# A change to a kernel

A Trainium2 kernel in raw Bass. Each change is traced through the code before it is run; then its result is given, and at the end why.

## The inputs

From the reference program:

~~~python
D_MODEL = 1024
BATCH = 1
SEQ = 2048
DEPTH = 1
CTX_LEN = 256
GRID_W = 64
W_LRU = D_MODEL // 2
W_POOL = D_MODEL // 4
W_CONF = D_MODEL // 4
W_MIX = W_LRU + W_POOL + W_CONF
LRU_HEADS = 8
LRU_HD = W_LRU // LRU_HEADS
LRU_CONV = 4
LRU_C = 8.0
POOL_WINDOWS = (2, 4, 8, 16)
POOL_GROUPS = len(POOL_WINDOWS)
POOL_GD = W_POOL // POOL_GROUPS
CONF_K = 31
IN_WIDTHS = (W_LRU, W_LRU, W_POOL, W_POOL, W_CONF, W_CONF, W_CONF)
N_IN = sum(IN_WIDTHS)
IN_SPLITS = tuple(int(v) for v in np.cumsum(IN_WIDTHS)[:-1])
EPS = 1e-6
LN_EPS = 1e-5
kernel_name = "hybrid_lru_pool_conformer_dit"
~~~

The reference program's inputs, by name, type and shape:

~~~text
x: float32 [1, 2048, 1024]
c: float32 [1, 1024]
ctx: float32 [1, 256, 1024]
c_ctx: float32 [1024]
w_mod: float32 [1, 1024, 3072]
b_mod: float32 [1, 3072]
g_pre: float32 [1, 1024]
w_in: float32 [1, 1024, 2304]
lru_conv_w: float32 [1, 4, 512]
lru_conv_b: float32 [1, 512]
lru_wa: float32 [1, 2, 8, 64, 64]
lru_ba: float32 [1, 2, 512]
lru_wx: float32 [1, 2, 8, 64, 64]
lru_bx: float32 [1, 2, 512]
lru_lambda: float32 [1, 2, 512]
pool_w: float32 [1, 4, 64, 64]
pool_scale: float32 [1, 256]
conf_dw: float32 [1, 31, 256]
conf_dw_b: float32 [1, 256]
conf_ln_g: float32 [1, 256]
conf_ln_b: float32 [1, 256]
conf_pw: float32 [1, 256, 256]
w_out: float32 [1, 1024, 1024]
g_post: float32 [1, 1024]
~~~

## The kernel

This version passes the check below. Parts that the changes do not touch are left out, as marked.

~~~python
import concourse.bass as bass
from concourse import mybir
from contextlib import ExitStack
P = 128
D = 1024
SEQ = 2048
CTX = 256
KD = D // P
CH = 512
NCH = SEQ // CH
TPC = CH // P
NT_IN = 18
V_LRU, G_LRU, V_POOL, G_POOL, V_CONF, GG_CONF, G_CONF = 0, 4, 8, 10, 12, 14, 16
# ... lines 14 to 62 stand in the diff
    ACT = mybir.ActivationFunctionType
    ALU = mybir.AluOpType
    es = ExitStack()
    with es:
        base = (nc.sbuf_base + 31) // 32 * 32
        end = nc.sbuf_usable_end
        def at(name, shape, off, dt=f32):
            return nc.alloc_sbuf_tensor_at(name, shape, dt, offset=off)
# ... lines 71 to 73 left out
            def take(self, name, shape, dt=f32):
                t = at(name, shape, self.off, dt)
                n = 4
                for v in shape[1:]:
                    n *= v
                self.off += (n + 31) // 32 * 32
                assert self.off <= self.limit, (name, self.off, self.limit)
                return t
        fixed = Area(base, end)
        x0 = fixed.off
        xTh = fixed.take("xTh", [P, KD, SEQ], f32r)
        xTl = fixed.take("xTl", [P, KD, SEQ], f32r)
# ... lines 86 to 102 stand in the diff
        fbuf = a2.take("fbuf", [P, 4, CH])
        ident = a2.take("ident", [P, P])
        mrow = a2.take("mrow", [2, 2 * D])
        a3 = Area(r0, end)
# ... lines 107 to 111 left out
        Ib = a3.take("Ib", [P, 2, CH])
        Ab = a3.take("Ab", [P, 2, CH])
        Qb = a3.take("Qb", [P, 2, CH])
# ... lines 115 to 122 stand in the diff
        lr = a4.take("lr", [P, 2, 2, CH])
        lsh = a4.take("lsh", [P, 2, CH], f32r)
        lsl = a4.take("lsl", [P, 2, CH], f32r)
        ly = a4.take("ly", [P, 2, CH])
# ... lines 127 to 131 left out
        pdh = a4.take("pdh", [P, CH], f32r)
        pdl = a4.take("pdl", [P, CH], f32r)
        py = a4.take("py", [P, CH])
# ... lines 135 to 144 stand in the diff
        z1 = a5.off
        zh = a5.take("zh", [P, 2, KD, CH], f32r)
        zl = a5.take("zl", [P, 2, KD, CH], f32r)
        zsize = 4 * KD * CH
        wg = [at("wg0", [P, KD, CH], z1 + zsize), at("wg1", [P, KD, CH], z1 + 3 * zsize)]
        ab = Area(w0, r0)
# ... lines 151 to 157 stand in the diff
        sqj = a6.take("sqj", [P, D])
        gbc = a6.take("gbc", [P, D])
# ... lines 160 to 174 left out
        def par_col(name, i=0, n=1):
            return prm[:, PAR[name] + i:PAR[name] + i + n]
        bank = [es.enter_context(nc.psum_tensor(f"bank{i}", [P, CH], f32)) for i in range(8)]
        pu = bank[0:2]
# ... lines 179 to 182 left out
        lmu, lvar, lpo, pmb = bank[2], bank[3], bank[4:6], bank[6:8]
        ob = [bank[2:4], bank[4:6], bank[6:8]]
        gob = bank[0:2]
        def sem(name):
            return es.enter_context(nc.semaphore(name))
        s_par, s_id, s_posc = sem("params_in"), sem("ident_ready"), sem("poscol_in")
        s_wm = [sem(f"wmod_in{m}") for m in range(8)]
        s_mrow, s_modT = sem("mod_rows"), sem("mod_turned")
        s_cs, s_mod, s_sc, s_kl = sem("silu_c"), sem("mod_psum"), sem("scales_ready"), sem("lru_consts")
        s_xin = [sem(f"x_in{g}") for g in range(NCH + 1)]
        s_pr, s_pad, s_pcd = sem("posrow_in"), sem("posrow_added"), sem("poscol_added")
        s_sqh, s_ssum, s_el = sem("squares_half"), sem("square_sums"), sem("exp_lam")
# ... lines 195 to 201 stand in the diff
        s_v, s_cv = [sem(f"v_in{b}") for b in range(2)], sem("convolved")
# ... lines 203 to 210 stand in the diff
        s_la, s_mu, s_zc, s_lsq, s_var = sem("ln_in"), sem("ln_mean"), sem("ln_centred"), sem("ln_squares"), sem("ln_var")
        s_lsd, s_lzn, s_lsi, s_lhi, s_llo = sem("ln_root"), sem("ln_normed"), sem("ln_silu"), sem("ln_hi"), sem("ln_lo")
        s_lpw, s_lye, s_lys = sem("conf_product"), sem("conf_y"), sem("conf_y_stored")
        s_pa = sem("pair_sums")
        s_pvi, s_psm, s_pd, s_pdh, s_pdl = sem("pool_in"), sem("pool_sums"), sem("pool_diff"), sem("pool_hi"), sem("pool_lo")
# ... lines 216 to 230 left out
        def group_cols(g):
            return (c3, c3 + CTX) if g == 0 else ((g - 1) * CH, g * CH)
        def rows(g, i, k0, k1):
            if g == 0:
# ... lines 235 to 240 stand in the diff
            return ap.rearrange("p (k j) -> p k j", j=P)
        def early_w(t):
            if t < 2:
                return wh[:, t], wl[:, t]
# ... lines 245 to 255 stand in the diff
            return (None, None) if s == 0 else (s - 1, NCH - s)
        def xc_piece(c):
            return xc[:, 0:CTX] if c is None or c == "ctx" else xc[:, CTX + c * CH:CTX + (c + 1) * CH]
# ... lines 259 to 287 left out
        def _(sp):
            sp.dma_start(prm[:], par).then_inc(s_par, 16)
            def load_rows(g):
                src = ctx if g == 0 else x[(g - 1) * CH:g * CH, :]
                for i in range(GROUPS[g][1]):
                    sp.dma_start(rows(g, i, 0, KD), src[i * P:(i + 1) * P, :].rearrange("p (k j) -> p k j", j=P)).then_inc(s_xin[g], 16)
            def load_pos(g):
                if g >= 2:
# ... lines 296 to 304 stand in the diff
            for m in range(8):
                sp.dma_start(wm[:, m], w_mod[m]).then_inc(s_wm[m], 16)
# ... lines 307 to 320 left out
            load_w(3)
            load_rows(4)
# ... lines 323 to 344 stand in the diff
                    sp.wait_ge(s_zl, n - 2)
                if c == 0 and k == 4:
                    sp.wait_ge(s_pys, 32)
# ... lines 348 to 359 left out
            for kind, n in TAIL:
# ... lines 361 to 375 left out
                    load_item(n + 3)
                if kind == "item" and n == 0:
# ... lines 378 to 385 stand in the diff
                    sp.dma_start(y_dram[4 + i, :, c * CH:(c + 1) * CH], pyo[:]).then_inc(s_pys, 16)
                if kind == "pw":
                    sp.wait_ge(s_lye, 2 * n + 2)
# ... lines 389 to 410 left out
        def _(pool):
            g = nc.gpsimd
            def round_hi(dst, src):
                return g.tensor_scalar(dst, src, 1.0, 1.0, ALU.mult, ALU.mult)
# ... lines 415 to 432 left out
            first, second = range(0, KD // 2), range(KD // 2, KD)
# ... lines 434 to 442 left out
                    add_rows(gi + 2)
                hi_group(gi, second)
# ... lines 445 to 450 stand in the diff
                g.dma_start(gwr[:], gate_w[t]).then_inc(s_gw, 16)
            def load_v(p):
                t, j = divmod(p, NCH + 1)
# ... lines 454 to 459 left out
                else:
                    a, b = max(c * CH - 2, 0), min((c + 1) * CH + 1, SEQ)
                    U = unit_of(V_LRU + t, NCH - 1)
# ... lines 463 to 496 left out
            def add_y(q):
# ... lines 498 to 500 left out
                for d, c in enumerate(step_chunks(s)):
                    pool.wait_ge(s_st, 2 * q + d + 1)
                    yc = yrow[:, c * CH:(c + 1) * CH]
                    g.tensor_tensor(out=yc, in0=yc, in1=Qb[:, d, :], op=ALU.add).then_inc(s_ya, 1)
# ... lines 505 to 540 stand in the diff
                here, after = (NCH + 1) * t, (NCH + 1) * (t + 1)
# ... lines 542 to 549 left out
                    load_v(after)
# ... lines 551 to 583 stand in the diff
                if n:
                    pool.wait_ge(s_pd, n)
                U = unit_of(V_POOL + i, NCH - 1)
# ... lines 587 to 589 left out
                off = a - (c * CH - PH)
# ... lines 591 to 594 left out
                g.dma_start(pv[:, off:off + b - a], u_dram[V_POOL + i, :, a:b]).then_inc(s_pvi, 16)
# ... lines 596 to 602 stand in the diff
                pool.wait_ge(s_pool, zero_waits(n))
                pool.wait_ge(s_pvi, 16 * (n + 1))
                h = slice(64, 128)
                g.tensor_tensor(out=pa[:, 0:W2 - 1], in0=pv[:, 0:W2 - 1], in1=pv[:, 1:W2], op=ALU.add).then_inc(s_pa, 1)
# ... lines 607 to 620 left out
            def z_hi(n):
# ... lines 622 to 627 left out
                round_hi(zh[:, c % 2, k, :], yb[:, n % 3, :]).then_inc(s_zh, 1)
# ... lines 629 to 635 stand in the diff
                    pool_sums(2 * n)
# ... lines 637 to 658 left out
        def _(act):
            a = nc.scalar
            act.wait_ge(s_par, 16)
            a.activation(cs, par_col("c", 0, 16), ACT.Silu).then_inc(s_cs, 1)
            a.activation(lt[:, 0:8], par_col("lam", 0, 8), ACT.Abs).then_inc(s_el, 1)
# ... lines 664 to 675 stand in the diff
                    if gi == 0:
                        if i == 0:
                            act.wait_ge(s_xin[0], 16 * (CTX // P))
# ... lines 679 to 693 left out
            def modulate(gi, ks=range(KD)):
                n = GROUPS[gi][1] * P
                so = mo + (16 if gi == 0 else 0)
                for k in ks:
# ... lines 698 to 702 left out
                    a.activation(fbuf[:, idx % 4, 0:n], tp[idx % 4][:, 0:n], ACT.Identity,
                                 scale=col(so + k), bias=col(so + 8 + k)).then_inc(s_f, 1)
            def evac(U):
# ... lines 706 to 713 stand in the diff
                act.wait_ge(s_pg, q + 1)
                for d in range(2):
                    r = gr[q % 2][d][:, 0:n]
                    a.activation(r, r, ACT.Sigmoid, bias=par_col("lru_ba", 4 * d + t)).then_inc(s_sig, 1)
                for d in range(2):
                    if q:
                        act.wait_ge(s_st, 2 * (q - 1) + d + 1)
                    a.activation(Ib[:, d, 0:n], gi_[d][:, 0:n], ACT.Sigmoid,
                                 bias=par_col("lru_bx", 4 * d + t)).then_inc(s_sig, 1)
# ... lines 723 to 734 left out
            def roots(q):
                s = q % (NCH + 1)
                n = CTX if s == 0 else CH
                for d in range(2):
# ... lines 739 to 751 stand in the diff
            root(0)
            w_hi(1)
# ... lines 754 to 767 left out
            for gi in range(1, NCH + 1):
# ... lines 769 to 772 left out
                    root(gi + 2)
# ... lines 774 to 793 stand in the diff
                    n += 1
                decays(q)
                while n < min(first + 2, upto):
# ... lines 797 to 819 left out
            def ln_swish(m):
                for i in range(2):
                    act.wait_ge(s_lzn, 2 * m + i + 1)
                    z = lr[:, m % 2, i, :]
                    a.activation(z, z, ACT.Silu, scale=par_col("ln_g", i),
                                 bias=par_col("ln_b", i)).then_inc(s_lsi, 1)
            def conf_evac(m):
                for i in range(2):
# ... lines 828 to 834 stand in the diff
                    act.wait_ge(s_pu, N_CU + len(UNITS))
                a.activation(woh[:, k, :], wor[:, k % 2, :], ACT.Copy).then_inc(s_woh, 1)
# ... lines 837 to 872 left out
        def _(dve):
            v = nc.vector
            chain = [0]
            def link(ins):
                chain[0] += 1
                ins.then_inc(s_dve, 1)
                dve.wait_ge(s_dve, chain[0])
            def stt(out, in0, sc, in1, op0, op1):
                return v.scalar_tensor_tensor(out=out, in0=in0, scalar=sc, in1=in1, op0=op0, op1=op1)
# ... lines 882 to 896 left out
            link(v.tensor_scalar(kp, sr, 8.0, None, ALU.mult))
            link(v.tensor_scalar(k2, sr, -16.0, None, ALU.mult))
            v.tensor_scalar(kn, sr, -8.0, None, ALU.mult).then_inc(s_kl, 1)
# ... lines 900 to 906 stand in the diff
                for i in range(TPC):
                    r = rows(gi, i, KD // 2, KD)
                    v.tensor_tensor(out=r, in0=r, in1=slices(posc[:]), op=ALU.add).then_inc(s_pcd, 1)
# ... lines 910 to 981 left out
                link(v.tensor_scalar(dst, vb[:, 0:n], w[0], par_col("conv_b", t), ALU.mult, ALU.add))
# ... lines 983 to 992 left out
            def scans(q):
                t, s = divmod(q, NCH + 1)
                n = CTX if s == 0 else CH
                for d, c in enumerate(step_chunks(s)):
# ... lines 997 to 1006 left out
                    A, B, O = Ab[:, d, 0:n], I, o
                    if d:
                        A, B, O = A[:, ::-1], B[:, ::-1], o[:, ::-1]
                    ins = v.tensor_tensor_scan(out=O, data0=A, data1=B, initial=0.0 if s == 0 else carry[:, d:d + 1],
                                               op0=ALU.mult, op1=ALU.add)
                    if s == NCH:
                        ins.then_inc(s_st, 1)
                    else:
                        link(ins)
# ... lines 1016 to 1044 stand in the diff
            for q in range(STEPS):
                t, s = divmod(q, NCH + 1)
                here, after = (NCH + 1) * t, (NCH + 1) * (t + 1)
                if s == 0:
                    conv(here + 2)
# ... lines 1050 to 1072 stand in the diff
                    dve.wait_ge(s_psm, n // 2 + 1)
                else:
                    W2, up, add = CH + 2 * PH, slice(64, 128), ALU.add
# ... lines 1076 to 1166 left out
        def _(pe):
            mm = nc.tensor.matmul
            def mm3(out, wh_, wl_, xh_, xl_, first, last):
                mm(out, wh_, xh_, start=first, stop=False)
                mm(out, wh_, xl_, start=False, stop=False)
                return mm(out, wl_, xh_, start=False, stop=last)
# ... lines 1173 to 1186 left out
            def transposes(gi, ks=range(KD)):
# ... lines 1188 to 1190 left out
                for k in ks:
# ... lines 1192 to 1194 left out
                    for i in range(GROUPS[gi][1]):
                        ins = nc.tensor.transpose(tp[idx % 4][:, i * P:(i + 1) * P],
                                                  rows(gi, i, k, k + 1)[:, 0, :], ident[:])
                    ins.then_inc(s_tp, 1)
            def project(U, h, l, xh, xl, n):
                if U >= 2:
                    pe.wait_ge(s_ev, U - 1)
                for k in range(KD):
                    ins = mm3(pu[U % 2][:, 0:n], h[:, k, :], l[:, k, :], xh[:, k], xl[:, k], k == 0, k == KD - 1)
# ... lines 1204 to 1209 stand in the diff
                cols = slice(c * CH, (c + 1) * CH)
                project(N_CU + n, wh[:, o % 2], wl[:, o % 2], xTh[:, :, cols], xTl[:, :, cols], CH)
# ... lines 1212 to 1237 left out
            for gi in range(1, NCH + 1):
                if gi < NCH:
                    transposes(gi + 1, first)
                unit(2 * gi - 2)
                if gi < NCH:
# ... lines 1243 to 1249 stand in the diff
                    q += 1
            assert q == STEPS
            for kind, n in TAIL:
                if kind == "unit":
# ... lines 1254 to 1260 stand in the diff
                        pe.wait_ge(s_st, 2 * STEPS)
                    for i in range(2):
                        ins = mm(lmu[:], onesk[:], la[:, i, :], start=(i == 0), stop=(i == 1))
                    ins.then_inc(s_mu, 1)
                if kind == "var":
# ... lines 1266 to 1268 left out
                    for i in range(2):
                        ins = mm(lvar[:], onesk[:], lq[:, i, :], start=(i == 0), stop=(i == 1))
                    ins.then_inc(s_var, 1)
                if kind == "pw":
                    pe.wait_ge(s_twl, 2)
                    pe.wait_ge(s_llo, 2 * n + 2)
                    if n:
# ... lines 1276 to 1282 stand in the diff
                    i, c = POOL_JOBS[n]
                    pe.wait_ge(s_twl, 2)
# ... lines 1285 to 1316 left out
        return np.concatenate([np.sin(ang), np.cos(ang)], axis=-1).astype(np.float32)
    row = enc(np.arange(SEQ) // 64).reshape(NCH, TPC, P, D // 2).transpose(0, 2, 1, 3)
    return np.ascontiguousarray(row), enc(np.arange(P) % 64)
def pool_edges():
    import numpy as np
    e = np.ones((P, 2, 2, PH), np.float32)
    for i, h, w in ((0, 0, 2), (0, 1, 4), (1, 0, 8), (1, 1, 16)):
        for t in range(PH):
            e[64 * h:64 * h + 64, i, 0, t] = w / min(w, t + w // 2)
# ... lines 1326 to 1331 stand in the diff
    from concourse import mybir as mb
    from concourse.bass_utils import run_bass_kernel_spmd
    a = {k: np.asarray(v) for k, v in inputs.items()}
    def cols(v):
        return v.reshape(-1, P).T
    c2 = np.stack([a["c"][0].reshape(KD, P), a["c_ctx"].reshape(KD, P)], axis=1).reshape(2 * KD, P).T
    par = np.concatenate([
# ... lines 1339 to 1345 stand in the diff
    pw = a["pool_w"][0].reshape(2, 2, 64, 64).transpose(1, 2, 0, 3)
    cw = a["conf_pw"][0].reshape(2, P, 2, P).transpose(1, 0, 2, 3).reshape(P, 4, P)
    pos_row, pos_col = position_tables()
    arrays = {
        "x": a["x"][0], "ctx": a["ctx"][0], "par": par,
# ... lines 1351 to 1357 stand in the diff
    f32 = mb.dt.float32
    feed, args = {}, []
    for name, v in arrays.items():
# ... lines 1361 to 1367 stand in the diff
    r = run_bass_kernel_spmd(nc, [feed], core_ids=[0])
    return r.results[0]["out_0"].reshape(1, SEQ, D)
~~~

## The check

Each version is built for the chip and then run in the instruction-level simulator with its race detector on. The run must end, and the outputs must be finite and agree with the reference within bounds. A version can fail by a data race, a semaphore race, a deadlock, NaN or inf, wrong values, a read of memory that it has not written, or a refusal by the build. The simulator fills memory that was never written with NaN and refuses most reads of bytes that still belong to an earlier tile.

## Change 1, to the kernel above

~~~diff
--- before.py
+++ after.py
@@ -14,49 +14,55 @@
 N_LRU = 4
 CONF_K = 31
 HALO = CONF_K // 2
+PHASES = 8
+NPH = SEQ // PHASES
+GROUP_CH = P // PHASES
+N_CONV = 256 // GROUP_CH
+REACH = (HALO + PHASES - 1) // PHASES
+SHIFTS = 2 * REACH + 1
 PH = 8
 EPS = 1e-6
 LN_EPS = 1e-5
 PAR = {}
 _n = 0
 for _name, _w in (("c", 16), ("b_mod", 16), ("g_pre", 8), ("lru_ba", 8), ("lru_bx", 8), ("lam", 8),
-                  ("conv_w", 16), ("conv_b", 4), ("pool_scale", 2), ("conf_dw", 2 * CONF_K),
-                  ("conf_dw_b", 2), ("ln_g", 2), ("ln_b", 2), ("pool_edge", 32)):
+                  ("conv_w", 16), ("conv_b", 4), ("pool_scale", 2), ("conf_dw_b", N_CONV),
+                  ("ln_g", 2), ("ln_b", 2), ("pool_edge", 32)):
     PAR[_name] = _n
     _n += _w
 N_PAR = _n
 ORDER = [0, 1, 12, 14, 13, 15, 2, 3, 8, 9, 4, 5, 6, 7, 10, 11, 16, 17]
-UNITS = [(o, c) for c in range(NCH) for o in (0, 1)] + [(o, c) for o in range(2, NT_IN) for c in range(NCH)]
+PROJECTIONS = [(o, c) for c in range(NCH) for o in (0, 1)] + [(o, c) for o in range(2, NT_IN) for c in range(NCH)]
 N_CU = N_LRU
+CONV_FROM = 18
+def unit_list():
+    units, convs = [], 0
+    for n, (o, c) in enumerate(PROJECTIONS):
+        units.append((o, c))
+        if n >= CONV_FROM and (n - CONV_FROM) % 2 == 0 and convs < N_CONV:
+            units.append(("conv", convs))
+            convs += 1
+    return units
+UNITS = unit_list()
+CONV_AT = [UNITS.index(("conv", g)) for g in range(N_CONV)]
+PROJ_AT = [UNITS.index(u) for u in PROJECTIONS]
+CONV_TILES = (V_CONF, V_CONF + 1, GG_CONF, GG_CONF + 1)
 def unit_of(tile, chunk):
     return N_CU + UNITS.index((ORDER.index(tile), chunk))
 STEPS = N_LRU * (NCH + 1)
 PIECES = ["ctx", 1, 0, NCH - 1, 2]
 LAST_PIECE = [0, 3, 4, 4, 4]
 LAST_USE = [0, 3, NCH, NCH, 3]
-CONF_FIRST = 3
-GATES_AFTER = [8 + 2 * min(q, CONF_FIRST) + 27 * max(q - CONF_FIRST, 0) // 10 for q in range(STEPS)]
-CONF_JOBS = [(i, c) for i in (0, 1) for c in range(NCH)]
-TAPS_IN_STEP = [13, 14, 18, 16, 13]
-def tap_plan():
-    taps = [(j, k) for j in range(len(CONF_JOBS)) for k in range(CONF_K)]
-    plan = [[] for _ in range(STEPS)]
-    for q in range(CONF_FIRST, STEPS):
-        n = TAPS_IN_STEP[q % (NCH + 1)] if q + 1 < STEPS else len(taps)
-        plan[q], taps = taps[:n], taps[n:]
-    first = [min(q for q in range(STEPS) if (j, 0) in plan[q]) for j in range(len(CONF_JOBS))]
-    last = [max(q for q in range(STEPS) if (j, CONF_K - 1) in plan[q]) for j in range(len(CONF_JOBS))]
-    return plan, first, last
-TAPS_BEHIND = 5
+GATES_AFTER = [PROJ_AT[8 + 23 * q // 10] for q in range(STEPS)]
+STEP_END = GATES_AFTER[1:] + [GATES_AFTER[-1] + 1]
+def convs_in_step(q, lead):
+    return [g for g in range(N_CONV) if GATES_AFTER[q] <= CONV_AT[g] - lead < STEP_END[q]]
 SIDE_BEHIND = ("mu", "pmm", "pw", "pool")
 SIDE_PIECES = 2
-TAP_PLAN, JOB_FIRST, JOB_LAST = tap_plan()
-JOB_LOAD = [CONF_FIRST - 1, CONF_FIRST] + [JOB_LAST[j - 2] + 1 for j in range(2, len(CONF_JOBS))]
-assert all(l < f for l, f in zip(JOB_LOAD, JOB_FIRST))
 def splits_before(q):
     t, s = divmod(q, NCH + 1)
     return (2 * NCH + 1) * t + (2 * s - 1 if s else 0)
-def mixer_kernel(nc, x, ctx, par, w_mod, b_gate, g_post, w_in, gate_w, pool_w, conf_pw, w_out,
+def mixer_kernel(nc, x, ctx, par, w_mod, b_gate, g_post, w_in, gate_w, pool_w, conv_dw, conf_pw, w_out,
                  pos_row, pos_col, u_dram, uc_dram, cv_dram, y_dram, out):
     f32 = mybir.dt.float32
     f32r = mybir.dt.float32r
@@ -86,17 +92,18 @@
         w0 = fixed.off
         wh = fixed.take("wh", [P, 2, KD, P], f32r)
         wl = fixed.take("wl", [P, 2, KD, P], f32r)
-        wraw = fixed.take("wraw", [P, KD, P])
         ustage = fixed.take("ustage", [P, 2, CH])
         prm = fixed.take("prm", [P, N_PAR])
         sml = fixed.take("sml", [P, 128])
         r0 = fixed.off
         wm = at("wm", [P, 8, KD, 256], x0)
         xg = at("xg", [P, KD, SEQ], x0 + 4 * KD * SEQ)
+        wraw = at("wraw", [P, 2, KD, P], w0 + 4 * 2 * KD * P)
         c3 = (NCH - 1) * CH
         a2 = Area(r0, end)
         cbuf = a2.take("cbuf", [P, CTX // P, KD, P])
         hcl = a2.take("hcl", [P, KD, CTX], f32r)
+        ewraw = at("ewraw", [P, 2, KD, P], a2.off)
         ewl = a2.take("ewl", [P, 2, KD, P], f32r)
         posr = a2.take("posr", [P, TPC, CH])
         posc = a2.take("posc", [P, CH])
@@ -115,8 +122,13 @@
         gwh = a3.take("gwh", [P, 4, P], f32r)
         gwl = a3.take("gwl", [P, 4, P], f32r)
         gwr = a3.take("gwr", [P, 4, 64])
-        czb = a3.take("czb", [P, 2, CH + 2 * HALO])
-        cgb = a3.take("cgb", [P, 2, CH + 2 * HALO])
+        cwh = a3.take("cvwh", [P, SHIFTS, P], f32r)
+        cwraw = at("cvwraw", [P, SHIFTS, P], a3.off)
+        cwl = a3.take("cvwl", [P, SHIFTS, P], f32r)
+        cg = at("cvg", [P, 2, NPH + 2 * REACH], a3.off)
+        czh = a3.take("cvzh", [P, 2, NPH + 2 * REACH], f32r)
+        cz = at("cvz", [P, 2, NPH + 2 * REACH], a3.off)
+        czl = a3.take("cvzl", [P, 2, NPH + 2 * REACH], f32r)
         a4 = Area(r0, end)
         la = a4.take("la", [P, 2, CH])
         lq = a4.take("lq", [P, 2, CH])
@@ -135,10 +147,11 @@
         pwr = a4.take("pwr", [P, 2, P])
         pwh = a4.take("pwh", [P, 2, P], f32r)
         pwl = a4.take("pwl", [P, 2, P], f32r)
-        cwr = a4.take("cwr", [P, 4, P])
-        cwh = a4.take("cwh", [P, 4, P], f32r)
-        cwl = a4.take("cwl", [P, 4, P], f32r)
+        pcwr = a4.take("pcwr", [P, 4, P])
+        pcwh = a4.take("pcwh", [P, 4, P], f32r)
+        pcwl = a4.take("pcwl", [P, 4, P], f32r)
         onesk = a4.take("onesk", [P, P])
+        crep = a4.take("crep", [P, KD, P])
         a5 = Area(x0, w0)
         woh = a5.take("woh", [P, KD, D], f32r)
         wol = a5.take("wol", [P, KD, D], f32r)
@@ -151,7 +164,6 @@
         wor = ab.take("wor", [P, 2, D])
         yb = ab.take("yb", [P, 3, CH])
         gb = ab.take("gb", [P, 3, CH])
-        crep = ab.take("crep", [P, KD, P])
         a6 = Area(r0, end)
         xres = a6.take("xres", [P, 2, D])
         tout = a6.take("tout", [P, 2, D])
@@ -195,7 +207,7 @@
         s_oss = sem("out_square_sum")
         s_sq, s_sd, s_xh = sem("squares"), sem("rms_root"), sem("xhat_ready")
         s_tp, s_f, s_hh, s_hl = sem("transposed"), sem("modulated"), sem("hT_hi"), sem("hT_lo")
-        s_wr, s_whi, s_wlo = sem("w_raw_in"), sem("w_hi"), sem("w_lo")
+        s_wr, s_whi, s_wlo = [sem(f"w_raw_in{b}") for b in range(2)], sem("w_hi"), sem("w_lo")
         s_pu, s_ev = sem("unit_done"), sem("unit_evacuated")
         s_us = [sem(f"u_stored{b}") for b in range(2)]
         s_gz, s_gw, s_gwh, s_gwl = sem("gatew_zeroed"), sem("gatew_in"), sem("gatew_hi"), sem("gatew_lo")
@@ -203,8 +215,10 @@
         s_sh, s_sl, s_pg, s_sig = sem("split_hi"), sem("split_lo"), sem("gates_done"), sem("sigmoids")
         s_aq, s_exp, s_m2, s_rt = sem("a_and_q"), sem("tanhs"), sem("one_minus_a2"), sem("roots")
         s_ix, s_st, s_ya, s_ys = sem("gated_input"), sem("scan_done"), sem("y_added"), sem("y_stored")
-        s_cgs, s_ct = sem("conf_sigmoid"), sem("conf_taps")
-        s_cl, s_cst = [sem(f"conf_in{b}") for b in range(2)], [sem(f"conf_stored{b}") for b in range(2)]
+        s_czero, s_cgs, s_cz = sem("conf_zeroed"), sem("conf_sigmoid"), sem("conf_glu")
+        s_czh, s_czl = sem("conf_z_hi"), sem("conf_z_lo")
+        s_cl = [sem(f"conf_in{b}") for b in range(2)]
+        s_cwr, s_cwhi, s_cwlo = sem("convw_in"), sem("convw_hi"), sem("convw_lo")
         s_dve = sem("dve_chain")
         s_pool = sem("pool_chain")
         s_tw, s_twz, s_twh, s_twl = sem("tailw_in"), sem("tailw_zero"), sem("tailw_hi"), sem("tailw_lo")
@@ -235,6 +249,10 @@
                 return cbuf[:, i, k0:k1, :]
             a = (g - 1) * CH + i * P
             return xg[:, k0:k1, a:a + P]
+        def phases(ap, n):
+            return ap.rearrange("p (j n) -> p j n", n=n)
+        def by_phase(ap):
+            return ap.rearrange("p (n j) -> p j n", j=PHASES)
         def low_place(g, k):
             return hcl[:, k, :] if g == 0 else xTl[:, k, (g - 1) * CH:g * CH]
         def slices(ap):
@@ -245,11 +263,13 @@
             a = c3 + CTX + (t - 2) * P
             return xTh[:, :, a:a + P], ewl[:, t - 2]
         W_JOBS = [(t, early_w(t)) for t in range(4)] + [(ORDER[o], (wh[:, o % 2], wl[:, o % 2])) for o in range(2, NT_IN)]
+        def w_raw(w):
+            return ewraw[:, w - 2] if w in (2, 3) else wraw[:, w % 2]
+        LAST_OF = [max(n for n, (oo, c) in enumerate(UNITS) if oo == o) for o in range(NT_IN)]
         def w_slot_free(w):
             if w < 4:
                 return 0
-            o = w - 2 - 2
-            return N_CU + max(n for n, (oo, c) in enumerate(UNITS) if oo == o) + 1
+            return N_CU + LAST_OF[w - 4] + 1
         def w_job_of(o):
             return o if o < 2 else o + 2
         def step_chunks(s):
@@ -296,9 +316,11 @@
                     sp.wait_ge(s_pad, TPC * (g - 1))
                 sp.dma_start(posr[:], pos_row[g - 1]).then_inc(s_pr, 16)
             def load_w(w):
-                if w >= 1:
-                    sp.wait_ge(s_wlo, w)
-                sp.dma_start(wraw[:], w_in[W_JOBS[w][0]]).then_inc(s_wr, 16)
+                if w >= 2:
+                    sp.wait_ge(s_wlo, w - 1)
+                if w_slot_free(w):
+                    sp.wait_ge(s_pu, w_slot_free(w))
+                sp.dma_start(w_raw(w), w_in[W_JOBS[w][0]]).then_inc(s_wr[w % 2], 16)
             def store_out(n):
                 sp.wait_ge(s_of, n + 1)
                 sp.dma_start(out[n * P:(n + 1) * P, :], tout[:, n % 2, :]).then_inc(s_out[n % 2], 16)
@@ -323,22 +345,49 @@
             load_pos(3)
             def store_u(U):
                 sp.wait_ge(s_ev, U + 1)
+                o, c = UNITS[U - N_CU] if U >= N_CU else (None, None)
                 if U < N_CU:
-                    dst, n = uc_dram[U], CTX
+                    dst, src = uc_dram[U], ustage[:, U % 2, 0:CTX]
+                elif o == "conv":
+                    dst, src = cv_dram[c], ustage[:, U % 2, 0:NPH]
+                elif ORDER[o] in CONV_TILES:
+                    dst = phases(u_dram[ORDER[o]], NPH)[:, :, c * CH // PHASES:(c + 1) * CH // PHASES]
+                    src = phases(ustage[:, U % 2, :], CH // PHASES)
                 else:
-                    o, c = UNITS[U - N_CU]
-                    dst, n = u_dram[ORDER[o], :, c * CH:(c + 1) * CH], CH
-                sp.dma_start(dst, ustage[:, U % 2, 0:n]).then_inc(s_us[U % 2], 16)
+                    dst, src = u_dram[ORDER[o], :, c * CH:(c + 1) * CH], ustage[:, U % 2, :]
+                sp.dma_start(dst, src).then_inc(s_us[U % 2], 16)
+            def load_conv_w(j):
+                if j:
+                    sp.wait_ge(s_pu, N_CU + CONV_AT[j - 1] + 1)
+                sp.dma_start(cwraw[:], conv_dw[j]).then_inc(s_cwr, 16)
+            def load_conv_z(j):
+                if j < 2:
+                    sp.wait_ge(s_czero, 2)
+                else:
+                    sp.wait_ge(s_pu, N_CU + CONV_AT[j - 2] + 1)
+                half, rows_ = divmod(j, P // GROUP_CH)
+                for tile, dst in ((V_CONF + half, cz), (GG_CONF + half, cg)):
+                    for c in range(NCH):
+                        U = unit_of(tile, c)
+                        sp.wait_ge(s_us[U % 2], 16 * (U // 2 + 1))
+                    src = u_dram[tile, rows_ * GROUP_CH:(rows_ + 1) * GROUP_CH, :].rearrange("c (j n) -> (c j) n", n=NPH)
+                    sp.dma_start(dst[:, j % 2, REACH:REACH + NPH], src).then_inc(s_cl[j % 2], 16)
+            def after_unit(n):
+                for o in range(2, NT_IN):
+                    if n == LAST_OF[o - 2]:
+                        load_w(o + 2)
+                for j in range(N_CONV):
+                    if n == (CONV_AT[j - 2] if j >= 2 else CONV_AT[0] - 3 + j):
+                        load_conv_z(j)
+                    if n == (CONV_AT[j - 1] if j else CONV_AT[0] - 3):
+                        load_conv_w(j)
             for U in range(N_CU):
                 store_u(U)
             for n in range(GATES_AFTER[-1] + 1):
                 if n == 0:
                     load_pos(4)
-                if n == 3:
-                    load_w(4)
                 store_u(N_CU + n)
-                if n % 4 == 2 and n >= 6:
-                    load_w((n + 2) // 4 + 3)
+                after_unit(n)
             def load_item(n):
                 c, k = ITEMS[n]
                 if n >= 3:
@@ -378,8 +427,7 @@
                     load_wg(1)
                 if kind == "unit":
                     store_u(N_CU + n)
-                    if n % 4 == 2 and (n + 2) // 4 + 3 < len(W_JOBS):
-                        load_w((n + 2) // 4 + 3)
+                    after_unit(n)
                 if kind == "pmm":
                     i, c = POOL_JOBS[n]
                     sp.wait_ge(s_pye, n + 1)
@@ -445,6 +493,8 @@
             pool.wait_ge(s_hl, 8 * (NCH + 1))
             g.memset(gwh[:].bitcast(f32), 0.0).then_inc(s_gz, 1)
             g.memset(gwl[:].bitcast(f32), 0.0).then_inc(s_gz, 1)
+            g.memset(cz[:], 0.0).then_inc(s_czero, 1)
+            g.memset(cg[:], 0.0).then_inc(s_czero, 1)
             def load_gate_w(t):
                 if t:
                     pool.wait_ge(s_gwl, 2 * t)
@@ -505,36 +555,25 @@
                 pool.wait_ge(s_ya, 4 * t + 2 * (s - 3) + 2)
                 for c in step_chunks(s):
                     g.dma_start(y_dram[t, :, c * CH:(c + 1) * CH], yrow[:, c * CH:(c + 1) * CH]).then_inc(s_ys, 16)
-            def load_conf(j):
-                i, c = CONF_JOBS[j]
-                cz, cg = czb[:, j % 2, :], cgb[:, j % 2, :]
-                if j >= 2:
-                    pool.wait_ge(s_cst[j % 2], 16 * (j // 2))
-                for tile in (V_CONF + i, GG_CONF + i):
-                    U = unit_of(tile, min(c + 1, NCH - 1))
-                    for back in (0, 1):
-                        pool.wait_ge(s_us[(U - back) % 2], 16 * ((U - back) // 2 + 1))
-                a, b = max(c * CH - HALO, 0), min((c + 1) * CH + HALO, SEQ)
-                off = a - (c * CH - HALO)
-                g.dma_start(cz[:, off:off + b - a], u_dram[V_CONF + i, :, a:b]).then_inc(s_cl[j % 2], 16)
-                g.dma_start(cg[:, off:off + b - a], u_dram[GG_CONF + i, :, a:b]).then_inc(s_cl[j % 2], 16)
-            def store_conf(j):
-                i, c = CONF_JOBS[j]
-                pool.wait_ge(s_ct, j + 1)
-                g.dma_start(cv_dram[i, :, c * CH:(c + 1) * CH], cgb[:, j % 2, 0:CH]).then_inc(s_cst[j % 2], 16)
+            def conv_z_hi(j):
+                pool.wait_ge(s_cz, j + 1)
+                mid = slice(REACH, REACH + NPH)
+                round_hi(czh[:, j % 2, mid], cz[:, j % 2, mid]).then_inc(s_czh, 1)
+            def conv_w_lo(j):
+                pool.wait_ge(s_cwhi, j + 1)
+                g.tensor_tensor(out=cwl[:], in0=cwraw[:], in1=cwh[:].bitcast(f32), op=ALU.subtract).then_inc(s_cwlo, 1)
             def w_lo(w):
                 pool.wait_ge(s_whi, w + 1)
                 h, l = W_JOBS[w][1]
-                g.tensor_tensor(out=l, in0=wraw[:], in1=h.bitcast(f32), op=ALU.subtract).then_inc(s_wlo, 1)
+                g.tensor_tensor(out=l, in0=w_raw(w), in1=h.bitcast(f32), op=ALU.subtract).then_inc(s_wlo, 1)
             load_gate_w(0)
             load_v(0)
-            w_lo(4)
             load_v(1)
             gate_w_hi(0)
             split(0)
             load_v(2)
             load_v(3)
-            done_w = 5
+            done_w = 4
             for q in range(STEPS):
                 t, s = divmod(q, NCH + 1)
                 more = t + 1 < N_LRU
@@ -551,33 +590,29 @@
                 if s == NCH and more:
                     load_v(after + 2)
                 gated_input(q)
-                upto = GATES_AFTER[q + 1] if q + 1 < STEPS else GATES_AFTER[-1] + 1
-                while done_w < len(W_JOBS) and 4 * (done_w - 3) < upto:
+                for j in convs_in_step(q, 4):
+                    conv_z_hi(j)
+                while done_w < len(W_JOBS) and LAST_OF[done_w - 4] + 1 < STEP_END[q]:
                     w_lo(done_w)
                     done_w += 1
+                for j in convs_in_step(q, 2):
+                    conv_w_lo(j)
                 if s == 3 and more:
                     load_v(after + 1)
-                for j in range(len(CONF_JOBS)):
-                    if JOB_LOAD[j] == q:
-                        load_conf(j)
                 add_y(q)
                 if s == NCH and more:
                     load_v(after + 3)
-                for j in range(len(CONF_JOBS)):
-                    if JOB_LAST[j] == q:
-                        store_conf(j)
             pool.wait_ge(s_ys, 64 * N_LRU)
-            for b in range(2):
-                pool.wait_ge(s_cst[b], 16 * len(CONF_JOBS) // 2)
+            pool.wait_ge(s_pu, N_CU + CONV_AT[-1] + 1)
             g.memset(pwr[:], 0.0).then_inc(s_twz, 1)
             g.memset(onesk[:], 1.0 / 256.0).then_inc(s_twz, 1)
             pool.wait_ge(s_twz, 1)
             for h in range(2):
                 g.dma_start(pwr[64 * h:64 * h + 64, :, 64 * h:64 * h + 64], pool_w[h]).then_inc(s_tw, 16)
-            g.dma_start(cwr[:], conf_pw).then_inc(s_tw, 16)
+            g.dma_start(pcwr[:], conf_pw).then_inc(s_tw, 16)
             pool.wait_ge(s_tw, 48)
             round_hi(pwh[:], pwr[:]).then_inc(s_twh, 1)
-            round_hi(cwh[:], cwr[:]).then_inc(s_twh, 1)
+            round_hi(pcwh[:], pcwr[:]).then_inc(s_twh, 1)
             W2 = CH + 2 * PH
             def load_pool(n):
                 i, c = POOL_JOBS[n]
@@ -596,7 +631,13 @@
             def load_ln(n):
                 if n:
                     pool.wait_ge(s_zc, 2 * n)
-                g.dma_start(la[:], cv_dram[:, :, n * CH:(n + 1) * CH].rearrange("i p n -> p i n")).then_inc(s_la, 16)
+                else:
+                    for U in range(N_CU + CONV_AT[-1] - 1, N_CU + CONV_AT[-1] + 1):
+                        pool.wait_ge(s_us[U % 2], 16 * (U // 2 + 1))
+                part = slice(n * CH // PHASES, (n + 1) * CH // PHASES)
+                for i in range(2):
+                    src = cv_dram[8 * i:8 * i + 8].rearrange("g (c j) n -> (g c) j n", j=PHASES)
+                    g.dma_start(phases(la[:, i, :], CH // PHASES), src[:, :, part]).then_inc(s_la, 16)
             def zero_waits(n):
                 return sum((c == 0) + (c == NCH - 1) for i, c in POOL_JOBS[:n + 1])
             def pool_sums(n):
@@ -629,7 +670,7 @@
             load_ln(0)
             load_pool(0)
             for kind, n in TAIL:
-                if kind == "unit" and n % 4 == 0 and done_w < len(W_JOBS):
+                if kind == "unit" and done_w < len(W_JOBS) and n == LAST_OF[done_w - 4] + 1:
                     w_lo(done_w)
                     done_w += 1
                 if kind == "mu":
@@ -664,12 +705,12 @@
             act.wait_ge(s_el, 1)
             a.activation(lt[:, 8:16], lt[:, 0:8], ACT.Exp, scale=-1.0).then_inc(s_el, 1)
             def w_hi(w):
-                act.wait_ge(s_wr, 16 * (w + 1))
+                act.wait_ge(s_wr[w % 2], 16 * (w // 2 + 1))
                 if w_slot_free(w):
                     act.wait_ge(s_pu, w_slot_free(w))
                 if w in (2, 3):
                     act.wait_ge(s_mod, 8)
-                a.activation(W_JOBS[w][1][0], wraw[:], ACT.Copy).then_inc(s_whi, 1)
+                a.activation(W_JOBS[w][1][0], w_raw(w), ACT.Copy).then_inc(s_whi, 1)
             def squares(gi):
                 for i in range(GROUPS[gi][1]):
                     T = tiles_before(gi) + i
@@ -706,8 +747,17 @@
                 act.wait_ge(s_pu, U + 1)
                 if U >= 2:
                     act.wait_ge(s_us[U % 2], 16 * (U // 2))
-                n = CTX if U < N_CU else CH
-                a.activation(ustage[:, U % 2, 0:n], pu[U % 2][:, 0:n], ACT.Copy).then_inc(s_ev, 1)
+                o, c = UNITS[U - N_CU] if U >= N_CU else (None, None)
+                if U < N_CU:
+                    ins = a.activation(ustage[:, U % 2, 0:CTX], pu[U % 2][:, 0:CTX], ACT.Copy)
+                elif o == "conv":
+                    ins = a.activation(ustage[:, U % 2, 0:NPH], pu[U % 2][:, 0:NPH], ACT.Identity,
+                                       bias=par_col("conf_dw_b", c))
+                elif ORDER[o] in CONV_TILES:
+                    ins = a.activation(phases(ustage[:, U % 2, :], CH // PHASES), by_phase(pu[U % 2][:]), ACT.Copy)
+                else:
+                    ins = a.activation(ustage[:, U % 2, :], pu[U % 2][:], ACT.Copy)
+                ins.then_inc(s_ev, 1)
             def sigmoids(q):
                 t, s = divmod(q, NCH + 1)
                 n = CTX if s == 0 else CH
@@ -739,13 +789,15 @@
                     act.wait_ge(s_m2, 2 * q + d + 1)
                     r = gr[q % 2][d][:, 0:n]
                     a.activation(r, r, ACT.Sqrt).then_inc(s_rt, 1)
-            def conf_sigmoid(j):
-                i, c = CONF_JOBS[j]
-                lo = HALO if c == 0 else 0
-                hi = CH + HALO if c == NCH - 1 else CH + 2 * HALO
+            def conv_sigmoid(j):
                 act.wait_ge(s_cl[j % 2], 32 * (j // 2 + 1))
-                cg = cgb[:, j % 2, :]
-                a.activation(cg[:, lo:hi], cg[:, lo:hi], ACT.Sigmoid).then_inc(s_cgs, 1)
+                x_ = cg[:, j % 2, REACH:REACH + NPH]
+                a.activation(x_, x_, ACT.Sigmoid).then_inc(s_cgs, 1)
+            def conv_w_hi(j):
+                act.wait_ge(s_cwr, 16 * (j + 1))
+                if j:
+                    act.wait_ge(s_pu, N_CU + CONV_AT[j - 1] + 1)
+                a.activation(cwh[:], cwraw[:], ACT.Copy).then_inc(s_cwhi, 1)
             first, second = range(0, KD // 2), range(KD // 2, KD)
             w_hi(0)
             squares(0)
@@ -774,20 +826,21 @@
                 evac(N_CU + 2 * gi - 2)
                 if gi < NCH:
                     modulate(gi + 1, second)
-                if gi == NCH:
-                    w_hi(4)
                 evac(N_CU + 2 * gi - 1)
             def unit_side(n):
-                if n % 4 == 0 and n // 4 + 3 < len(W_JOBS):
-                    w_hi(n // 4 + 3)
+                for o in range(2, NT_IN):
+                    if n == LAST_OF[o - 2] + 1:
+                        w_hi(o + 2)
+                for j in range(N_CONV):
+                    if n == CONV_AT[j] - 4:
+                        conv_sigmoid(j)
+                    if n == CONV_AT[j] - 1:
+                        conv_w_hi(j)
                 evac(N_CU + n)
             n = 8
             for q in range(STEPS):
                 sigmoids(q)
-                for j in range(len(CONF_JOBS)):
-                    if JOB_LOAD[j] + 1 == q:
-                        conf_sigmoid(j)
-                upto = GATES_AFTER[q + 1] if q + 1 < STEPS else GATES_AFTER[-1] + 1
+                upto = STEP_END[q]
                 first = n
                 while n < min(first + 1, upto):
                     unit_side(n)
@@ -828,7 +881,8 @@
                     act.wait_ge(s_lpw, 2 * m + i + 1)
                     if m and i == 0:
                         act.wait_ge(s_lys, 32 * m)
-                    a.activation(ly[:, i, :], lpo[i][:], ACT.Copy).then_inc(s_lye, 1)
+                    a.activation(ly[:, i, :].rearrange("p (n j) -> p n j", j=PHASES),
+                                 lpo[i][:].rearrange("p (j n) -> p n j", j=PHASES), ACT.Copy).then_inc(s_lye, 1)
             def out_weights_hi(k):
                 act.wait_ge(s_wor[k % 2], 16 * (k // 2 + 1))
                 if k == 0:
@@ -900,7 +954,7 @@
             def w_lo(w):
                 dve.wait_ge(s_whi, w + 1)
                 h, l = W_JOBS[w][1]
-                v.tensor_tensor(out=l, in0=wraw[:], in1=h.bitcast(f32), op=ALU.subtract).then_inc(s_wlo, 1)
+                v.tensor_tensor(out=l, in0=w_raw(w), in1=h.bitcast(f32), op=ALU.subtract).then_inc(s_wlo, 1)
             def add_cols(gi):
                 dve.wait_ge(s_xin[gi], 16 * TPC)
                 dve.wait_ge(s_posc, 16)
@@ -1016,29 +1070,16 @@
                         last = o[:, 0:1] if d else o[:, n - 1:n]
                         v.tensor_copy(carry[:, d:d + 1], last).then_inc(s_st, 1)
                         dve.wait_ge(s_st, 2 * q + d + 1)
-            def glu(j):
-                i, c = CONF_JOBS[j]
-                lo = HALO if c == 0 else 0
-                hi = CH + HALO if c == NCH - 1 else CH + 2 * HALO
+            def conv_glu(j):
                 dve.wait_ge(s_cgs, j + 1)
-                cz, cg = czb[:, j % 2, :], cgb[:, j % 2, :]
-                link(v.tensor_tensor(out=cz[:, lo:hi], in0=cz[:, lo:hi], in1=cg[:, lo:hi], op=ALU.mult))
-                if c == 0:
-                    link(v.memset(cz[:, 0:HALO], 0.0))
-                if c == NCH - 1:
-                    link(v.memset(cz[:, CH + HALO:], 0.0))
-            def tap(j, k):
-                if k == 0:
-                    glu(j)
-                i, c = CONF_JOBS[j]
-                cz, acc = czb[:, j % 2, :], cgb[:, j % 2, 0:CH]
-                w = par_col("conf_dw", CONF_K * i + k)
-                if k == 0:
-                    link(v.tensor_scalar(acc, cz[:, 0:CH], w, par_col("conf_dw_b", i), ALU.mult, ALU.add))
-                elif k < CONF_K - 1:
-                    link(stt(acc, cz[:, k:k + CH], w, acc, ALU.mult, ALU.add))
-                else:
-                    stt(acc, cz[:, k:k + CH], w, acc, ALU.mult, ALU.add).then_inc(s_ct, 1)
+                mid = slice(REACH, REACH + NPH)
+                v.tensor_tensor(out=cz[:, j % 2, mid], in0=cz[:, j % 2, mid], in1=cg[:, j % 2, mid],
+                                op=ALU.mult).then_inc(s_cz, 1)
+            def conv_z_lo(j):
+                dve.wait_ge(s_czh, j + 1)
+                mid = slice(REACH, REACH + NPH)
+                v.tensor_tensor(out=czl[:, j % 2, mid], in0=cz[:, j % 2, mid], in1=czh[:, j % 2, mid].bitcast(f32),
+                                op=ALU.subtract).then_inc(s_czl, 1)
             conv(0)
             gate_w_lo(0)
             conv(1)
@@ -1050,23 +1091,21 @@
                     conv(here + 3)
                 if s == 1:
                     conv(here + 4)
-                behind = min(TAPS_BEHIND, len(TAP_PLAN[q]))
-                ahead = len(TAP_PLAN[q]) - behind
-                for j, k in TAP_PLAN[q][:ahead]:
-                    tap(j, k)
                 if s == NCH and t + 1 < N_LRU:
                     gate_w_lo(t + 1)
                 one_minus_a2(q)
-                for j, k in TAP_PLAN[q][ahead:]:
-                    tap(j, k)
+                for j in convs_in_step(q, 4):
+                    conv_glu(j)
                 scans(q)
+                for j in convs_in_step(q, 4):
+                    conv_z_lo(j)
                 if s == NCH - 1 and t + 1 < N_LRU:
                     conv(after)
                 if s == NCH and t + 1 < N_LRU:
                     conv(after + 1)
             dve.wait_ge(s_twh, 2)
             v.tensor_tensor(out=pwl[:], in0=pwr[:], in1=pwh[:].bitcast(f32), op=ALU.subtract).then_inc(s_twl, 1)
-            v.tensor_tensor(out=cwl[:], in0=cwr[:], in1=cwh[:].bitcast(f32), op=ALU.subtract).then_inc(s_twl, 1)
+            v.tensor_tensor(out=pcwl[:], in0=pcwr[:], in1=pcwh[:].bitcast(f32), op=ALU.subtract).then_inc(s_twl, 1)
             def pool_diff(n):
                 i, c = POOL_JOBS[n]
                 if i == 0:
@@ -1204,6 +1243,16 @@
                 ins.then_inc(s_pu, 1)
             def unit(n):
                 o, c = UNITS[n]
+                if o == "conv":
+                    U = N_CU + n
+                    pe.wait_ge(s_cwlo, c + 1)
+                    pe.wait_ge(s_czl, c + 1)
+                    pe.wait_ge(s_ev, U - 1)
+                    for m in range(SHIFTS):
+                        ins = mm3(pu[U % 2][:, 0:NPH], cwh[:, m, :], cwl[:, m, :], czh[:, c % 2, m:m + NPH],
+                                  czl[:, c % 2, m:m + NPH], m == 0, m == SHIFTS - 1)
+                    ins.then_inc(s_pu, 1)
+                    return
                 w = w_job_of(o)
                 pe.wait_ge(s_wlo, w + 1)
                 pe.wait_ge(s_hl, 8 * (c + 2))
@@ -1243,7 +1292,7 @@
                     transposes(gi + 1, second)
                 unit(2 * gi - 1)
             q = 0
-            for n in range(8, GATES_AFTER[-1] + 1):
+            for n in range(2 * NCH, GATES_AFTER[-1] + 1):
                 unit(n)
                 if q < STEPS and GATES_AFTER[q] == n:
                     gates(q)
@@ -1254,7 +1303,7 @@
                     unit(n)
                 if kind == "mu":
                     pe.wait_ge(s_twz, 2)
-                    pe.wait_ge(s_la, 16 * (n + 1))
+                    pe.wait_ge(s_la, 32 * (n + 1))
                     if n:
                         pe.wait_ge(s_zc, 2 * n)
                     else:
@@ -1276,7 +1325,7 @@
                         pe.wait_ge(s_lye, 2 * n)
                     for m in range(2):
                         for k in range(2):
-                            ins = mm3(lpo[m][:], cwh[:, 2 * k + m, :], cwl[:, 2 * k + m, :], lsh[:, k, :], lsl[:, k, :],
+                            ins = mm3(lpo[m][:], pcwh[:, 2 * k + m, :], pcwl[:, 2 * k + m, :], lsh[:, k, :], lsl[:, k, :],
                                       k == 0, k == 1)
                         ins.then_inc(s_lpw, 1)
                 if kind == "pmm":
@@ -1326,6 +1375,18 @@
             back = PH - t
             e[64 * h:64 * h + 64, i, 1, t] = w / min(w, back + w // 2)
     return e.reshape(P, 32)
+def banded(w):
+    import numpy as np
+    out = np.zeros((N_CONV, GROUP_CH, PHASES, SHIFTS, GROUP_CH, PHASES), w.dtype)
+    grouped = w.reshape(CONF_K, N_CONV, GROUP_CH)
+    for m in range(SHIFTS):
+        for j in range(PHASES):
+            for i in range(PHASES):
+                k = PHASES * (m - REACH) + j - i + HALO
+                if 0 <= k < CONF_K:
+                    for c in range(GROUP_CH):
+                        out[:, c, j, m, c, i] = grouped[k, :, c]
+    return out.reshape(N_CONV, P, SHIFTS, P)
 def kernel(**inputs):
     import numpy as np
     import concourse.bacc as bacc
@@ -1339,7 +1400,7 @@
         c2, cols(a["b_mod"][0, :2 * D]), cols(a["g_pre"][0]), cols(a["lru_ba"][0]), cols(a["lru_bx"][0]),
         cols(a["lru_lambda"][0]), cols(a["lru_conv_w"][0].reshape(4, N_LRU, P).transpose(1, 0, 2)),
         cols(a["lru_conv_b"][0]), cols(a["pool_scale"][0]),
-        cols(a["conf_dw"][0].reshape(CONF_K, 2, P).transpose(1, 0, 2)), cols(a["conf_dw_b"][0]),
+        np.repeat(a["conf_dw_b"][0].reshape(N_CONV, GROUP_CH), PHASES, axis=1).T,
         cols(a["conf_ln_g"][0]), cols(a["conf_ln_b"][0]), pool_edges()], axis=1)
     gw = np.stack([a["lru_wa"][0], a["lru_wx"][0]], axis=1)
     gw = gw.reshape(2, 2, N_LRU, 2, 64, 64).transpose(2, 3, 4, 0, 1, 5).reshape(N_LRU, P, 4, 64)
@@ -1351,7 +1412,7 @@
         "w_mod": a["w_mod"][0].reshape(KD, P, 12, 256).transpose(2, 1, 0, 3),
         "b_gate": a["b_mod"][0, 2 * D:], "g_post": a["g_post"][0],
         "w_in": a["w_in"][0].reshape(KD, P, NT_IN, P).transpose(2, 1, 0, 3),
-        "gate_w": gw, "pool_w": pw, "conf_pw": cw, "w_out": a["w_out"][0],
+        "gate_w": gw, "pool_w": pw, "conv_dw": banded(a["conf_dw"][0]), "conf_pw": cw, "w_out": a["w_out"][0],
         "pos_row": pos_row, "pos_col": pos_col,
     }
     nc = bacc.Bacc("TRN2", target_bir_lowering=False, num_devices=1)
@@ -1361,7 +1422,7 @@
         v = np.ascontiguousarray(v)
         feed[f"in_{name}"] = v
         args.append(nc.dram_tensor(f"in_{name}", v.shape, mb.dt.from_np(v.dtype), kind="ExternalInput").ap())
-    for name, shape in (("u", (NT_IN, P, SEQ)), ("uc", (N_LRU, P, CTX)), ("cv", (2, P, SEQ)), ("y", (KD, P, SEQ))):
+    for name, shape in (("u", (NT_IN, P, SEQ)), ("uc", (N_LRU, P, CTX)), ("cv", (N_CONV, P, NPH)), ("y", (KD, P, SEQ))):
         args.append(nc.dram_tensor(f"scratch_{name}", shape, f32, kind="Internal").ap())
     args.append(nc.dram_tensor("out_0", (SEQ, D), f32, kind="ExternalOutput").ap())
     mixer_kernel(nc, *args)
~~~

### Trace

**Step 1. Hunks in order.**
- Constants: `PHASES`, `NPH`=256, `GROUP_CH`=16, `N_CONV`=16, `REACH`=2 and `SHIFTS`=5 are added. The tap plan goes, `UNITS` gains ("conv", g) entries, `GATES_AFTER` is recomputed and `prm` columns change.
- Fixed area: the old `wraw` goes, and a two-slot `wraw` is laid over `wl`; `ewraw` is laid over `ewl`.
- a3: `czb`/`cgb` go. `cwh`, `cwl` (with `cwraw` over it), `czh` (with `cg` over it) and `czl` (with `cz` over it) arrive.
- a4: the old cw names become `pcw*`, and `crep` moves here from `ab`.
- Semaphores: `s_wr` is split by parity; `s_czero`, `s_cz`, `s_czh`, `s_czl`, `s_cwr`, `s_cwhi`, `s_cwlo` are new.
- SP: `load_w`, `store_u`, `load_conv_w`, `load_conv_z`, `after_unit`.
- Pool: memsets, `conv_z_hi`, `conv_w_lo`, the `w_lo` schedule, `load_ln` from the new `cv_dram` layout.
- Activation: `w_hi`, `evac` by kind, `conv_sigmoid`, `conv_w_hi`, `unit_side`, a permuted `conf_evac`.
- DVE: `conv_glu` and `conv_z_lo` replace the taps.
- PE: a conv branch in `unit`, a new `s_la` count.
- Host: `banded`, repeated bias, `cv` shape (16, 128, 256).

**Step 2. The unit list by hand.** Projections 0 to 7 alternate o=0 and o=1; then o=2 is 8–11, o=3 is 12–15, o=4 is 16–19. `n >= CONV_FROM and (n - CONV_FROM) % 2 == 0` first holds at n=18, so indices 0 to 18 are projections and conv 0 is index 19. Projections 19 and 20 take 20 and 21, conv 1 takes 22, and so on: `CONV_AT[g]` = 19 + 3g, ending at 64. `LAST_OF[0]`=6, `LAST_OF[1]`=7, `LAST_OF[2]`=11, `LAST_OF[3]`=15. `GATES_AFTER` runs from 8 (q=0) to 67 (q=19).

**Step 3. Does the in-place weight split lose data?** For w≥4, o=w-2 has the parity of w, so `wraw[:, w % 2]` is exactly `wl[:, o % 2]`. `w_hi` reads it, increments `s_whi`, and `w_lo` overwrites the same elements. The next DMA into the slot follows `sp.wait_ge(s_pu, w_slot_free(w))`: for w=4 that is 4+6+1=11, after PE has finished o=0. Two loads of one parity are separated by `s_wlo >= w-1`, so `s_wr[w % 2]` has one load in flight. Closed by those two waits.

**Step 4. Space and initial bytes.** Per partition a3 loses 2·2·542·4 = 8672 bytes and gains 2·2560+2·2080 = 9280, while the fixed area loses 4096 for `wraw` and 48 columns of `prm`. The margin improves. The bytes of the halo columns of `czh` and `czl` are zeroed by the memsets of `cg` and `cz`, which share them; the later writes touch only `REACH:REACH+NPH`. The first use waits on `s_czero`≥2. No never-written byte is read there, but the halo columns of `czh` and `czl` were last written as `cg` and `cz`.

**Step 5. When is conv input 0 loaded?** SP runs, for each n, `store_u(N_CU + n)` and then `after_unit(n)`. In `after_unit`, `if n == (CONV_AT[j - 2] if j >= 2 else CONV_AT[0] - 3 + j): load_conv_z(j)`. For j=0 that is n = 16; for j=1, n = 17; for j=2, n = 19. `store_u` at n=16 begins with `sp.wait_ge(s_ev, U + 1)`, U=20, so SP needs `s_ev` ≥ 21. That is the evacuation of unit 16.
`load_conv_z(0)` also waits for all four chunks of tiles 12 and 14. Tile 14 is `ORDER[3]`, so its last chunk is unit 15 (U=19): `s_us[1]` ≥ 16·(19//2+1) = 160.

**Step 6. When does the Activation engine want it?** `unit_side(n)` does `if n == CONV_AT[j] - 4: conv_sigmoid(j)` and ends with `evac(N_CU + n)`. For j=0 this is n = 15. `conv_sigmoid(0)` starts with `act.wait_ge(s_cl[j % 2], 32 * (j // 2 + 1))`, i.e. `s_cl[0]` ≥ 32.
The question is whether anything else increments `s_cl[0]` before. The only increments are the two DMAs in `load_conv_z`, 16 each, and j=0 is the first call of that parity.
So Activation, in `unit_side(15)`, waits for DMAs that SP issues after unit 16 is evacuated. Activation evacuates units 15 and 16 only after this wait. It is one in-order instruction stream, so the evacuation behind the wait cannot run first. SP is held at `store_u` for n=15 on `s_ev` ≥ 20, the value that `evac(19)` would give.
The input is also a true dependency: the load reads the GG_CONF chunk that `evac` of unit 15 must produce, so the cycle does not hang on SP's program order alone.

**Step 7. Is `unit_side(15)` reached?** Act starts at n=8, and with `STEP_END[q]` of 10, 12, 14, 17 for q=0..3 (8+23q//10: 8, 10, 12, 14, 17) it runs n=15 in step 3. Before it, `w_hi(6)` at n=12 has its load at n=11 after `LAST_OF[2]`, and Pool's matching `w_lo` sits in that step. Nothing in the printed code skips n=15. The other engines then stop: PE finishes at most units 15 and 16, then needs `s_ev` ≥ U-1 for unit 17; DVE waits in `conv_glu` for `s_cgs`; Pool waits in `conv_z_hi` for `s_cz`.

**Step 8. Later convs for comparison.** j=1: load at 17, sigmoid at 22-4=18, in order. j=2: load at 19, sigmoid at 21. j=15: load at `CONV_AT[13]`=58, sigmoid at 60. Only j=0 is inverted, and it is the first met.

**Step 9. Remaining places, briefly.** Pool step 8 issues `conv_w_lo(5)` (34-2=32 in [30,33)) while `conv_w_hi(5)` sits at n=33, at the head of Act's step 9 after `sigmoids(9)`. `split` of step 9 is not after `gated_input(8)` in the printed block, so it appears to come earlier, in left-out lines; not decisive. The `load_conv_z` rearrangement `(c j) n` merges, since SEQ = 8·256. `banded` gives k = 8(m-2)+j-i+15, matching input offset 8·time shift + phase. `load_ln` adds 32 per chunk, and PE waits for 32·(n+1). `crep` sits in a4; its writer is left out.

**Step 10. Weighing.** The cycle Activation (`s_cl[0]` ≥ 32 in `unit_side(15)`) → SP (`s_ev`) → Activation is certain on every schedule and comes before any conv is computed. No earlier race, bad operand or space refusal was found. The forecast is a hang around unit 15, with no output to compare.

Verdict before the run: it deadlocks (chance of passing: 3 in 100).

### Result

The version deadlocked.

~~~text
DeadlockException: Deadlock detected!
simulate(): machine quiescent with 19 timeline(s) still parked — deadlock:
  core 0 I-199: parked on SemWait { wait: SyncWait { sync_type: semaphore, id: 141, ant_name: Some("unit_evacuated"), wait_mode: sem_ge_imm, wait_value: Some(13), wait_reg: None }, receive_overhead_ns: 0 }
  core 0 I-2003: parked on SemWait { wait: SyncWait { sync_type: semaphore, id: 153, ant_name: Some("gates_done"), wait_mode: sem_ge_imm, wait_value: Some(1), wait_reg: None }, receive_overhead_ns: 8 }
  core 0 I-3340: parked on SemWait { wait: SyncWait { sync_type: semaphore, id: 156, ant_name: Some("tanhs"), wait_mode: sem_ge_imm, wait_value: Some(1), wait_reg: None }, receive_overhead_ns: 7 }
  core 0 I-5082: parked on SemWait { wait: SyncWait { sync_type: semaphore, id: 139, ant_name: Some("w_lo"), wait_mode: sem_ge_imm, wait_value: Some(5), wait_reg: None }, receive_overhead_ns: 12 }
  core 0 I-982: parked on SemWait { wait: SyncWait { sync_type: semaphore, id: 153, ant_name: Some("gates_done"), wait_mode: sem_ge_imm, wait_value: Some(1), wait_reg: None }, receive_overhead_ns: 35 }
[cut]
~~~

## Why change 1 failed

Another version passed the same check. Against the failing version:

~~~diff
--- before.py
+++ after.py
@@ -34,7 +34,7 @@
 ORDER = [0, 1, 12, 14, 13, 15, 2, 3, 8, 9, 4, 5, 6, 7, 10, 11, 16, 17]
 PROJECTIONS = [(o, c) for c in range(NCH) for o in (0, 1)] + [(o, c) for o in range(2, NT_IN) for c in range(NCH)]
 N_CU = N_LRU
-CONV_FROM = 18
+CONV_FROM = 20
 def unit_list():
     units, convs = [], 0
     for n, (o, c) in enumerate(PROJECTIONS):
@@ -377,7 +377,7 @@
                     if n == LAST_OF[o - 2]:
                         load_w(o + 2)
                 for j in range(N_CONV):
-                    if n == (CONV_AT[j - 2] if j >= 2 else CONV_AT[0] - 3 + j):
+                    if n == (CONV_AT[j - 2] if j >= 2 else CONV_AT[0] - 6 + j):
                         load_conv_z(j)
                     if n == (CONV_AT[j - 1] if j else CONV_AT[0] - 3):
                         load_conv_w(j)
@@ -493,8 +493,8 @@
             pool.wait_ge(s_hl, 8 * (NCH + 1))
             g.memset(gwh[:].bitcast(f32), 0.0).then_inc(s_gz, 1)
             g.memset(gwl[:].bitcast(f32), 0.0).then_inc(s_gz, 1)
-            g.memset(cz[:], 0.0).then_inc(s_czero, 1)
-            g.memset(cg[:], 0.0).then_inc(s_czero, 1)
+            g.memset(czl[:].bitcast(f32), 0.0).then_inc(s_czero, 1)
+            g.memset(czh[:].bitcast(f32), 0.0).then_inc(s_czero, 1)
             def load_gate_w(t):
                 if t:
                     pool.wait_ge(s_gwl, 2 * t)
@@ -568,12 +568,13 @@
                 g.tensor_tensor(out=l, in0=w_raw(w), in1=h.bitcast(f32), op=ALU.subtract).then_inc(s_wlo, 1)
             load_gate_w(0)
             load_v(0)
+            w_lo(4)
             load_v(1)
             gate_w_hi(0)
             split(0)
             load_v(2)
             load_v(3)
-            done_w = 4
+            done_w = 5
             for q in range(STEPS):
                 t, s = divmod(q, NCH + 1)
                 more = t + 1 < N_LRU
@@ -826,6 +827,8 @@
                 evac(N_CU + 2 * gi - 2)
                 if gi < NCH:
                     modulate(gi + 1, second)
+                if gi == NCH:
+                    w_hi(4)
                 evac(N_CU + 2 * gi - 1)
             def unit_side(n):
                 for o in range(2, NT_IN):
~~~

PE is parked on `w_lo` at 5: likely unit 8, the first with o=2, whose `pe.wait_ge(s_wlo, w + 1)` has w=4. Nothing can supply that fifth increment.

On the Activation engine, the change removed `if gi == NCH: w_hi(4)` and relied on `unit_side`, which calls it at `n == LAST_OF[o - 2] + 1`. For o=2 that is 7, but the loop starts at `n = 8`, so `w_hi(4)` is never issued.

On Pool, `w_lo(4)` left the prologue for the step loop, behind `gated_input(0)`. PE issues `gates(0)` only after unit 8 (`GATES_AFTER[0]` is 8). One `gates_done` wait at 1 is likely `sigmoids(0)`, the other Pool's. `unit_evacuated` at 13 is `store_u` of unit 8; `tanhs` is downstream, likely DVE.

The repair puts `w_hi(4)` back in the `gi == NCH` pass and `w_lo(4)` before the loop, with `done_w = 5`. Both are needed: the first supplies the high half, the second takes the low half out of the cycle. That is a cure.

The rule comes from the code: a wait whose increment is never issued, or lies behind that wait's own result, cannot end. A chip would hang too; the debugging page lists unsatisfiable semaphore waits as a cause.

The trace in hindsight. The outcome was right, the cause wrong: the run stopped at unit 8, before `conv_sigmoid(0)`.

Step 7 decided it falsely. "Nothing in the printed code skips n=15" overlooks that Activation stops in `sigmoids(0)`. "PE finishes at most units 15 and 16" should be units 0 to 7. Step 8's "it is the first met" and step 10's "certain on every schedule" fall with it; step 7 checked `w_hi(6)`, never `w_hi(4)`. Step 7's waits of DVE in `conv_glu` and of Pool in `conv_z_hi` are false as well: both calls belong to step 3, and neither engine leaves step 0. PE waits on `s_wlo` for unit 8, not on `s_ev` for unit 17, and step 10's "hang around unit 15" is wrong in the same way.

The `s_cl[0]` inversion recounts correctly: sigmoid at 15, load at 16. It is a second deadlock, not run. The passing version lacks it: `CONV_FROM = 20` puts conv 0 at 21, and `CONV_AT[0] - 6 + j` loads at 15, before the sigmoid at 17.

Step 9 rested partly on left-out lines.

To carry over. When hand-placed prologue calls are folded into a loop's schedule, evaluate the trigger for the first item against the loop's actual start, and check on each engine that the call still precedes the waits that depend on it.
